# A change to a kernel

A Trainium2 kernel in raw Bass. Each change is traced through the code before it is run; then its result is given, and at the end why.

## The inputs

From the reference program:

~~~python
D_MODEL = 1024
BATCH = 1
SEQ = 256
DEPTH = 2
DEC_BATCH = 1
DEC_SEQ = 64
PAST_LEN = 256
CHUNK = 64
EPS = 1e-6
F32 = jnp.float32
D_RNN = 512
RNN_BLOCKS = 8
RNN_BLOCK = D_RNN // RNN_BLOCKS
CONV_W = 4
LRU_C = 8.0
D_POOL = 512
POOL_WINDOWS = (2, 4, 8, 16)
POOL_GROUPS = 4
POOL_GROUP = D_POOL // POOL_GROUPS
POOL_HIST = 15
N_HEADS = 8
HEAD_DIM = 64
ROT_DIM = HEAD_DIM // 4
ROPE_THETA = 500000.0
D_ATT = N_HEADS * 2 * HEAD_DIM
Q_BLOCK = 128
N_BRANCH = 3
IN_COLS = 2 * D_RNN + D_POOL + 3 * D_ATT + N_BRANCH * D_MODEL
PEER_HEADS = 8
D_KEY = 256
N_KEYS = 128
N_EXPERTS = N_KEYS * N_KEYS
PEER_TOPK = 16
PEER_BLOCK = 256
kernel_name = 'hybrid_rglru_pool_diffattn_peer_stream_step'
~~~

The reference program's inputs, by name, type and shape:

~~~text
x_prompt: float32 [1, 256, 1024]
x_sample: float32 [1, 64, 1024]
cache_k: float32 [2, 1, 256, 8, 2, 64]
cache_v: float32 [2, 1, 256, 8, 128]
state_conv: float32 [2, 1, 3, 512]
state_lru: float32 [2, 1, 512]
state_pool: float32 [2, 1, 15, 512]
norm1_g: float32 [2, 1024]
w_in: float32 [2, 1024, 7680]
conv_w: float32 [2, 4, 512]
conv_b: float32 [2, 512]
lru_wa: float32 [2, 8, 64, 64]
lru_ba: float32 [2, 512]
lru_wx: float32 [2, 8, 64, 64]
lru_bx: float32 [2, 512]
lru_L: float32 [2, 512]
pool_w: float32 [2, 4, 128, 128]
pool_scale: float32 [2, 512]
lam_q1: float32 [2, 64]
lam_k1: float32 [2, 64]
lam_q2: float32 [2, 64]
lam_k2: float32 [2, 64]
subln_g: float32 [2, 128]
proj_a: float32 [2, 512, 1024]
proj_b: float32 [2, 512, 1024]
proj_c: float32 [2, 1024, 1024]
w_out: float32 [2, 1024, 1024]
norm2_g: float32 [2, 1024]
peer_wq: float32 [2, 1024, 2048]
peer_subkeys: float32 [2, 2, 128, 128]
peer_u: float32 [2, 16384, 1024]
peer_v: float32 [2, 16384, 1024]
final_g: float32 [1024]
~~~

## The kernel

This version passes the check below. Parts that the changes do not touch are left out, as marked.

~~~python
from contextlib import ExitStack
import numpy as np
import concourse.bass as bass
from concourse import mybir
F32 = mybir.dt.float32
U32 = mybir.dt.uint32
ALU = mybir.AluOpType
ACT = mybir.ActivationFunctionType
AX_X = mybir.AxisListType.X
P = 128
DEPTH, D_MODEL, SEQ, DEC_SEQ, PAST = 2, 1024, 256, 64, 256
TOK = SEQ + DEC_SEQ
TILES = 3
TOKD = TILES * P
KC = D_MODEL // P
D_RNN = D_POOL = 512
RC = D_RNN // P
CONV_W, POOL_HIST, CHUNK = 4, 15, 64
HEADS, HD = 8, 64
HW = 2 * HD
ROT = HD // 8
N_BRANCH = 3
COL_Q = 2 * D_RNN + D_POOL
COL_G = COL_Q + 3 * HEADS * HW
# ... lines 25 to 28 left out
FAR = -1e30
LOW = -3e38
SCALE = HD ** -0.5
# ... lines 32 to 37 left out
ROW = dict(conv_state=0, pool_state=3, lru_state=18, conv_w=19, conv_b=23, lru_ba=24, lru_bx=25,
# ... lines 39 to 87 left out
class Signal:
    def __init__(self, sem, per_layer, unit=1, start=0):
# ... lines 90 to 100 stand in the diff
    with ctx:
        def sb(name, shape, dt=F32):
            return ctx.enter_context(nc.sbuf_tensor(name, shape, dt))
        started = []
        def signal(name, per_layer, unit=1, start=0):
            s = Signal(ctx.enter_context(nc.semaphore(name)), per_layer, unit, start)
            if start:
                started.append(s)
            return s
        def landing(name, per_layer):
            return signal(name, per_layer, 16)
# ... lines 112 to 114 left out
            def cut(*shape, at=None):
                n = int(np.prod(shape))
                a = used[0] if at is None else at
                assert a + n <= size, (name, a, n)
                used[0] = a + n
                v = t[:, a:a + n]
                names = "abc"[:len(shape)]
                if len(shape) > 1:
                    v = v.rearrange(f"p ({' '.join(names)}) -> p {' '.join(names)}",
                                    **{names[i]: shape[i] for i in range(len(shape))})
                return v
            return cut
        X = sb("X", [P, TILES, D_MODEL])
        HT = sb("HT", [P, KC, TOKD])
# ... lines 129 to 132 left out
        cut = parts("YT_SALL", 16 * TOK)
# ... lines 134 to 139 left out
        cut = parts("WQKV_E", 2 * KC * 3 * HW)
        WQKV = cut(2, KC * 3 * HW)
        WQKV = [WQKV[:, i, :].rearrange("p (c n) -> p c n", c=KC) for i in range(2)]
# ... lines 143 to 149 left out
        cut = parts("MIX_RINGS", 8 * ROW_UV)
# ... lines 151 to 161 left out
        XQ = cut(RC, XQ_W)
# ... lines 163 to 182 stand in the diff
        LAMV = cut(4, HD)
        POOLW = cut(RC, P)
        PT = sb("PT", [P, RC, NROW])
# ... lines 186 to 194 left out
        neg_lam = sb("neg_lam", [P, 1])
        LCON = sb("LCON", [P, 3])
        SUBG = sb("SUBG", [P, 1])
        QS = sb("QS", [P, 2, TOKD])
        ident = sb("ident", [P, P])
# ... lines 200 to 206 stand in the diff
        rstd = sb("rstd", [P, TILES])
# ... lines 208 to 219 stand in the diff
        rec = sb("rec", [P, TILES, 2])
# ... lines 221 to 238 left out
        ps = ctx.enter_context(nc.psum_tensor("ps", [P, 8 * 512], F32))
        def bank(i, a=0, b=512):
            return ps[:, i * 512 + a:i * 512 + b]
        setup = signal("setup", 0)
        loaded_x = landing("loaded_x", 0)
        loaded_t = landing("loaded_t", 0)
        gain_in = landing("gain_in", 2)
# ... lines 246 to 252 stand in the diff
        par_ps = signal("par_ps", 2)
        par_sb = signal("par_sb", 2)
# ... lines 255 to 275 left out
        so_ready = signal("so_ready", 1)
# ... lines 277 to 293 stand in the diff
        pta_ps = signal("pta_ps", HEADS)
        ptb_ps = signal("ptb_ps", HEADS)
        pta_ev = signal("pta_ev", HEADS, start=1)
        ptb_ev = signal("ptb_ev", HEADS, start=1)
        att_done = signal("att_done", HEADS, start=1)
        cache_free = signal("cache_free", HEADS, start=2)
        o_ev = signal("o_ev", HEADS, start=1)
# ... lines 301 to 340 left out
        shifted = signal("shifted", 2)
# ... lines 342 to 347 stand in the diff
            def row(name, n=1):
                return rows[ROW[name]:ROW[name] + n, :]
# ... lines 350 to 381 left out
        def _(sp):
            for t in range(2):
                sp.dma_start(X[:, t, :], x_prompt[0, t * P:(t + 1) * P, :]).then_inc(loaded_x.sem, 16)
            sp.dma_start(X[0:CHUNK, 2, :], x_sample[0]).then_inc(loaded_x.sem, 16)
            sp.dma_start(X[CHUNK:P, 2, :], x_sample[0]).then_inc(loaded_x.sem, 16)
# ... lines 387 to 396 left out
            with sp.Fori(0, DEPTH) as l:
# ... lines 398 to 406 left out
                for dst, src in loads:
                    sp.dma_start(dst, src).then_inc(small_in.sem, 16)
                for u in range(1, 3 * HB):
# ... lines 410 to 428 stand in the diff
                sp.nop(nofuse=True)
                sp.dma_start(G, gains[bass.ds(l * 2 + 1, 1)].rearrange("a d -> (a d)").partition_broadcast(P))\
# ... lines 431 to 436 left out
                def half(i, src):
# ... lines 438 to 443 left out
                sp.wait_ge(*kv_stored.at(l, HEADS))
# ... lines 445 to 451 left out
                def chunk_weights(c):
                    dc = c // 2
                    for i in CHUNK_W[c % 2]:
# ... lines 455 to 459 left out
                        half(i, merge_w[l, i, BLOCK_OF[dc]]).then_inc(half_in[i].sem, 16)
# ... lines 461 to 489 left out
            sp.dma_start(y_sample[0], HN[2][0:DEC_SEQ, :]).then_inc(stored.sem, 16)
            sp.wait_ge(stored.sem, 3 * 16)
        @block.gpsimd
        def _(pool):
            for s in started:
                pool.sem_inc(s.sem, s.start)
            pool.memset(ident[:, :], 0.0).then_inc(setup.sem, 1)
            pool.memset(twins[:, :], 0.0).then_inc(setup.sem, 1)
            pool.memset(rows[:, :], 0.0).then_inc(setup.sem, 1)
# ... lines 499 to 512 left out
            pool.dma_start(ROTT[:, :, :, :], rot_table.rearrange("t p a r -> p t a r"))\
# ... lines 514 to 542 stand in the diff
                t, first = ORDER[n][0], GROUP * STEPS.index((n, 0))
                pool.wait_ge(*idx_ready.at(l, n + 1))
                for j in range(PICKS_T[t]):
                    p = first + j
                    r = SLOT_OF[p]
                    if NTH[p] == 0:
# ... lines 549 to 552 left out
                        if r == 10:
                            pool.wait_ge(*half_used[4].at(l, KC))
# ... lines 555 to 560 left out
                    pool.nop(nofuse=True)
# ... lines 562 to 570 stand in the diff
                                   (lru_prompt[l], ST_LP, 1), (lru_sample[l], ST_LS, 1)):
# ... lines 572 to 579 left out
        def _(pe):
            pe.wait_ge(setup.sem, 13)
            def norm_turn(l, n, tiles):
                for t in tiles:
                    pe.wait_ge(*hn_ready.at(l, n * TILES + t + 1))
                    for a in range(TURNS):
# ... lines 586 to 588 left out
                        for c in range(KC // TURNS):
                            i = pe.transpose(bank(TURN_BANK[n][t] + a, c * P, (c + 1) * P),
# ... lines 591 to 612 stand in the diff
                for c in range(KC):
# ... lines 614 to 713 left out
            def rest_scores(l, h):
                pe.wait_ge(*pq_ev.at(l, PH + h + 1))
                for k in range(2):
                    for t in range(2):
# ... lines 718 to 777 stand in the diff
                t = ORDER[STEPS[s][0]][0]
# ... lines 779 to 794 left out
            with pe.Fori(0, DEPTH) as l:
# ... lines 796 to 818 left out
                for c in range(RC):
                    for j, wt in enumerate((BDA, BDX)):
                        if c >= 1:
                            pe.wait_ge(*sig_ev.at(l, 2 * c - 1 + j))
                        pe.matmul(bank(6 + j, 0, XC_W), wt[:, c, :], XC[:, c, :],
# ... lines 824 to 830 stand in the diff
# ... lines 831 to 841 left out
# ... lines 842 to 852 stand in the diff
                for hh in range(HEADS):
# ... lines 854 to 860 stand in the diff
# ... lines 861 to 926 left out
        def _(act):
# ... lines 928 to 935 left out
            def turned(l, n, tiles):
                for t in tiles:
                    for a in range(TURNS):
                        act.wait_ge(*nt_ps.at(l, (n * TILES + t) * TURNS + a + 1))
# ... lines 940 to 973 stand in the diff
                act.activation(GEX[:, half, :], BSM[:, :], ACT.Exp, accum_out=GSM[:, half:half + 1])\
# ... lines 975 to 987 left out
            with act.Fori(0, DEPTH) as l:
# ... lines 989 to 1004 left out
                act.activation(LE[:, :], LD[:, :], ACT.Exp).then_inc(lam_exp.sem, 1)
# ... lines 1006 to 1008 left out
                act.activation(spt[:, 2, :], spt[:, 1, :], ACT.Ln, bias=1.0).then_inc(sp_ln.sem, 1)
# ... lines 1010 to 1012 left out
                for c in range(RC):
                    for j, (dst, row) in enumerate(((RG, "lru_ba"), (IG, "lru_bx"))):
                        act.wait_ge(*bd_ps.at(l, 2 * c + j + 1))
                        act.activation(dst[:, c, :], bank(6 + j, 0, XC_W), ACT.Sigmoid,
                                       bias=PT[:, c, ROW[row]:ROW[row] + 1]).then_inc(sig_ev.sem, 1)
# ... lines 1018 to 1025 left out
                act.drain().then_inc(decay.sem, 1)
# ... lines 1027 to 1043 stand in the diff
                def gates(u):
# ... lines 1045 to 1050 left out
                for hh in range(HEADS):
                    act.wait_ge(*yt_ps.at(l, hh + 1))
# ... lines 1053 to 1068 left out
                def first_queries(h):
                    act.wait_ge(*pq_ps.at(l, h + 1))
                    act.activation(QS[:, :, 0:P], two(bank(7, 0, 2 * P)), ACT.Copy).then_inc(pq_ev.sem, 1)
# ... lines 1072 to 1147 left out
        def _(dve):
            dve.wait_ge(setup.sem, 13)
            dve.wait_ge(loaded_x.sem, 4 * 16)
            def fence():
                dve.drain()
            def normed(l, n, t):
                dve.wait_ge(*sq_done.at(l, n * TILES + t + 1))
                dve.reciprocal(rstd[:, t:t + 1], sd[:, t:t + 1])
                fence()
# ... lines 1157 to 1205 stand in the diff
                dve.tensor_copy(STG, lists(t, h))
# ... lines 1207 to 1342 left out
            with dve.Fori(0, DEPTH) as l:
# ... lines 1344 to 1440 left out
                dve.tensor_copy(SO[:, :, ST_LS:ST_LS + 1], RG[:, :, XC_W - 1:XC_W])
# ... lines 1442 to 1453 stand in the diff
                dve.reciprocal(sso[:, :, :], rso[:, :, :])
# ... lines 1455 to 1459 left out
                for u in range(GB):
# ... lines 1461 to 1469 left out
                    dve.tensor_tensor(M0[:, u * UNIT:(u + 1) * UNIT], sg[0], sg[2], ALU.add).then_inc(m0_ev.sem, 1)
                for n in range(GB):
                    dve.wait_ge(*xa_ps.at(l, n + 1))
                    x = X[:, 0, n * UNIT:(n + 1) * UNIT]
                    dve.tensor_tensor(x, x, bank(n, 0, UNIT), ALU.add).then_inc(xa_ev.sem, 1)
# ... lines 1475 to 1520 left out
                normed(l + 1, 0, 2)
# ... lines 1522 to 1528 stand in the diff
_OUTS = [(1, 256, 1024), (1, 64, 1024),
         (2, 1, 256, 8, 2, 64), (2, 1, 256, 8, 128), (2, 1, 3, 512), (2, 1, 512), (2, 1, 15, 512),
         (2, 1, 64, 8, 2, 64), (2, 1, 64, 8, 128), (2, 1, 3, 512), (2, 1, 512), (2, 1, 15, 512)]
def constants():
# ... lines 1533 to 1539 stand in the diff
    lam = [0.8 - 0.6 * np.exp(-0.3 * l) for l in range(DEPTH)]
    lc = np.array([[x, 1.0 - x, l * N_EXPERTS] for l, x in enumerate(lam)], np.float32)
    return {"rot_table": rot, "pool_inv": pool_inv, "layer_consts": lc}
def kernel(**inputs):
# ... lines 1544 to 1549 left out
    rows = {"peer_uv": _np.concatenate([inputs["peer_u"], inputs["peer_v"]], axis=-1)}
# ... lines 1551 to 1555 left out
    rows["gains"] = _np.concatenate([*(inputs[n][l:l + 1] for l in range(DEPTH) for n in ("norm1_g", "norm2_g")),
                                     inputs["final_g"].reshape(1, D_MODEL)])
# ... lines 1558 to 1563 stand in the diff
        args.append(nc.dram_tensor(f"in_{name}_dram", a.shape, _mybir.dt.from_np(a.dtype), kind="ExternalInput").ap())
    for i, shape in enumerate(_OUTS):
# ... lines 1566 to 1569 left out
~~~

## The check

Each version is built for the chip and then run in the instruction-level simulator with its race detector on. The run must end, and the outputs must be finite and agree with the reference within bounds. A version can fail by a data race, a semaphore race, a deadlock, NaN or inf, wrong values, a read of memory that it has not written, or a refusal by the build. The simulator fills memory that was never written with NaN and refuses most reads of bytes that still belong to an earlier tile. The race detector takes semaphore waits and drains, with what follows from them, as order. Queue order serves between TensorE's matmuls and transposes, except in the row-tile case below; on another engine it does not order a compute instruction's write after an earlier compute instruction's read, whatever the distance. It also counts as data races, when nothing orders them, two engines on one PSUM bank and 32-partition quadrant, reads included; two matmuls from different row tiles of one tiling mode into one bank and quadrant; and two Pool instructions in which different Q7 cores both read or both write the same 16 partitions, the cores being counted from each operand's start partition. A wait on an engine's compute instruction covers its earlier compute instructions. Most reads of SBUF or PSUM bytes last written under another tensor's name are refused, padding included.

## Change 1, to the kernel above

~~~diff
--- before.py
+++ after.py
@@ -90,11 +90,12 @@
         self.sem, self.per_layer, self.unit, self.start = sem, per_layer, unit, start
     def at(self, l, n):
         return self.sem, (l * self.per_layer + n) * self.unit + self.start
-def build(nc, x_prompt, x_sample, cache_k, cache_v, state_conv, state_lru, state_pool,
+def build(nc, x_prompt, x_sample, cache_v, state_conv, state_lru, state_pool,
           w_in, conv_w, conv_b, lru_wa, lru_ba, lru_wx, lru_bx, lru_L,
           pool_w, pool_scale, lam_q1, lam_k1, lam_q2, lam_k2, subln_g,
           peer_subkeys,
           rot_table, pool_inv, layer_consts, peer_uv, gains, merge_w, out_w, query_w,
+          qkv_w, past_k,
           y_prompt, y_sample, k_prompt, v_prompt, conv_prompt, lru_prompt, pool_prompt,
           k_sample, v_sample, conv_sample, lru_sample, pool_sample):
     ctx = ExitStack()
@@ -163,20 +164,21 @@
         S1 = cut(RC, XQ_W)
         S2 = cut(RC, XQ_W)
         OALL = cut(TILES, HEADS, HW)
-        ZH = cut(2, TILES * 3 * HW)
-        ZH = [ZH[:, i, :].rearrange("p (t n) -> p t n", t=TILES) for i in range(2)]
+        ZH = cut(2, 2, 3 * HW)
+        ZH = [ZH[:, i] for i in range(2)]
+        ZS = cut(2, 3 * HW)
         SUMS = [(S1, S2)[c % 2][:, c, :] for c in range(RC)]
         POOL_PARTS = ((POOL_HIST, SEQ, 0), (XQ_S + POOL_HIST, DEC_SEQ, SEQ))
         MT = cut(KC, 2 * P, at=0)
         SGA = cut(2, N_BRANCH, UNIT, at=3 * ROW_UV)
         M0 = cut(D_MODEL, at=4 * ROW_UV)
         MT0 = cut(KC, P)
-        QT = cut(2, TOKD, at=0)
-        KT = cut(2 * PAST + P)
+        QT = cut(TOKD, at=0)
+        KT = cut(TOKD)
         PR = [cut(2, P), cut(2, 2 * P), cut(2, PAST + DEC_SEQ)]
         PC = [cut(P), cut(2 * P), cut(3 * P)]
         PTA = cut(3 * P)
-        PTB = cut(3 * P)
+        PTB = cut(3 * CHUNK)
         SQ = cut(TILES, HW)
         rows = cut(D_RNN, at=10672)
         SKR = cut(2, NK)
@@ -200,7 +202,7 @@
         twins = sb("twins", [P, P])
         eps_c = sb("eps_c", [P, 1])
         iota16 = sb("iota16", [P, TOPK])
-        ROTT = sb("ROTT", [P, TILES, 2, ROT])
+        ROTT = sb("ROTT", [P, TILES, 2, 2 * ROT])
         PINV = sb("PINV", [P, 4, TOK])
         ss = sb("ss", [P, TILES])
         sd = sb("sd", [P, TILES])
@@ -208,12 +210,12 @@
         sso = sb("sso", [P, TILES, HEADS])
         rso = sb("rso", [P, TILES, HEADS])
         CKV = GC[:, D_MODEL:ROW_UV].rearrange("p (i a t e) -> p i a t e", i=2, a=2, t=2)
-        CK = [CKV[:, i, 0] for i in range(2)]
+        CK = [CKV[:, i, 0].rearrange("p t e -> p (t e)") for i in range(2)]
         CV = [CKV[:, i, 1] for i in range(2)]
         DG = GC[:, D_MODEL:D_MODEL + N_DG * CHUNK].rearrange("p (n c) -> p n c", n=N_DG)
         SG = sb("SG", [P, N_BRANCH, REST])
         HOT = sb("HOT", [P, 2, TOPK * TOPK])
-        rot_a = sb("rot_a", [P, 4, TILES, 4, ROT])
+        rot_a = sb("rot_a", [P, 2, 2, 4, 2 * ROT])
         mxs = sb("mxs", [P, TILES, 2])
         nb = sb("nb", [P, TILES, 2])
         sme = sb("sme", [P, TILES, 2])
@@ -246,7 +248,7 @@
         gain_used = signal("gain_used", 2)
         w_in_slot = [landing(f"w_in_slot{i}", SLOT_USES[i]) for i in range(SLOTS)]
         w_used = [signal(f"w_used{i}", SLOT_USES[i], start=1) for i in range(SLOTS)]
-        qkv_in = [landing(f"qkv_in{i}", 3 * HEADS // 2) for i in range(2)]
+        qkv_in = [landing(f"qkv_in{i}", HEADS // 2) for i in range(2)]
         qkv_used = [signal(f"qkv_used{i}", HEADS // 2, start=1) for i in range(2)]
         cache_in = [landing(f"cache_in{i}", 2 * HEADS // 2) for i in range(2)]
         layer_done = signal("layer_done", 4, start=1)
@@ -277,17 +279,17 @@
         so_ps = signal("so_ps", 1)
         so_sb = signal("so_sb", 1)
         so_out = landing("so_out", 6)
-        z_ps = signal("z_ps", TILES * HEADS)
-        z_ev = signal("z_ev", TILES * HEADS)
-        rot_mul = signal("rot_mul", 4 * HEADS)
-        rot_done = signal("rot_done", 2 * HEADS, start=1)
-        kv_out = [landing(f"kv_out{i}", 4 * HEADS // 2) for i in range(2)]
+        z_ps = signal("z_ps", 6 * HEADS // 2)
+        z_ev = signal("z_ev", 5 * HEADS // 2)
+        rot_mul = signal("rot_mul", 2 * 3 * HEADS // 2)
+        rot_done = signal("rot_done", 2 * 3 * HEADS // 2)
+        kv_out = [landing(f"kv_out{i}", (6, 2)[i] * HEADS // 2) for i in range(2)]
         kv_stored = signal("kv_stored", HEADS, start=1)
         qt_ps = signal("qt_ps", HEADS)
-        qt_ev = signal("qt_ev", 2 * HEADS)
+        qt_ev = signal("qt_ev", HEADS)
         kt_ps = signal("kt_ps", HEADS)
         kt_ev = signal("kt_ev", HEADS)
-        s_ps = signal("s_ps", TILES * HEADS)
+        s_ps = signal("s_ps", 2 * TILES * HEADS)
         nb_ready = signal("nb_ready", TILES * HEADS)
         ex_done = signal("ex_done", 2 * TILES * HEADS, start=1)
         p_ready = signal("p_ready", TILES * HEADS)
@@ -342,6 +344,14 @@
         acc_clear = signal("acc_clear", TILES)
         y_ready = signal("y_ready", 0)
         stored = landing("stored", 0)
+        def turn(h, t):
+            return 5 * (h // 2) + (t if t == 2 else t + 3 * (h % 2))
+        def products(h, t):
+            n = turn(h, t)
+            return n + 1 + (n + 3) // 5
+        def scores(t, m):
+            a = ps[:, ((3, 7), (4, 6), (5, 2))[t][m] * 512:][:, 0:(P, 2 * P, PAST + DEC_SEQ)[t]]
+            return a if t < 2 else a[0:DEC_SEQ]
         def bcast(row):
             return row.partition_broadcast(P)
         def small_loads(l):
@@ -410,19 +420,18 @@
                     ff_unit(u)
                 sp.wait_ge(*nt_ev.at(l, TILES * TURNS))
                 sp.nop(nofuse=True)
-                with sp.Fori(0, HEADS // 2) as g:
+                for g in range(HEADS // 2):
                     for par in range(2):
                         h = g * 2 + par
-                        sp.wait_ge(*qkv_used[par].at(l, g))
-                        for part in range(3):
-                            col = COL_Q + part * HEADS * HW + h * HW
-                            sp.dma_start(
-                                WQKV[par][:, :, part * HW:(part + 1) * HW],
-                                w_in[l, :, bass.ds(col, HW)].rearrange("(c p) n -> p c n", p=P))\
-                                .then_inc(qkv_in[par].sem, 16)
+                        if g:
+                            sp.wait_ge(*z_ps.at(l, products(h - par, 2) if par == 0 else products(h - 2, 1)))
+                            sp.nop(nofuse=True)
+                        sp.dma_start(WQKV[par].rearrange("p c n -> p (c n)"), qkv_w[l, h]).then_inc(qkv_in[par].sem, 16)
+                    for par in range(2):
+                        h = g * 2 + par
                         sp.wait_ge(*cache_free.at(l, h - 1))
-                        sp.dma_start(CK[par], cache_k[l, 0, :, h].rearrange("(t p) m d -> p t (m d)", p=P))\
-                            .then_inc(cache_in[par].sem, 16)
+                        sp.nop(nofuse=True)
+                        sp.dma_start(CK[par], past_k[l, h]).then_inc(cache_in[par].sem, 16)
                         sp.dma_start(CV[par], cache_v[l, 0, :, h].rearrange("(t p) e -> p t e", p=P))\
                             .then_inc(cache_in[par].sem, 16)
                 sp.wait_ge(*gain_used.at(l, 1))
@@ -514,29 +523,46 @@
                 .then_inc(loaded_t.sem, 16)
             pool.dma_start(PINV[:, :, :], pool_inv.partition_broadcast(P)).then_inc(loaded_t.sem, 16)
             pool.wait_ge(loaded_t.sem, 2 * 16)
-            def rotary(l, h_before, par):
-                h = h_before * 2 + par
-                z = ZH[par][:, :, 0:2 * HW].rearrange("p t (m d) -> p t m d", m=4)
-                x1, x2 = z[:, :, :, 0:ROT], z[:, :, :, ROT:2 * ROT]
-                cos = ROTT[:, :, 0, :].unsqueeze(2).to_broadcast([P, TILES, 4, ROT])
-                sin = ROTT[:, :, 1, :].unsqueeze(2).to_broadcast([P, TILES, 4, ROT])
-                pool.wait_ge(*z_ev.at(l, h * TILES + TILES))
-                pool.wait_ge(*rot_done.at(l, h * 2))
-                for n, (a, b) in enumerate(((x1, cos), (x2, sin), (x2, cos), (x1, sin))):
-                    pool.tensor_tensor(rot_a[:, n], a, b, ALU.mult).then_inc(rot_mul.sem, 1)
-                pool.wait_ge(*rot_mul.at(l, h * 4 + 4))
-                pool.tensor_tensor(x1, rot_a[:, 0], rot_a[:, 1], ALU.subtract).then_inc(rot_done.sem, 1)
-                pool.tensor_tensor(x2, rot_a[:, 2], rot_a[:, 3], ALU.add).then_inc(rot_done.sem, 1)
-                pool.wait_ge(*rot_done.at(l, h * 2 + 2))
+            def rotate(l, n, z, table):
+                tiles = z.shape[1]
+                z = z[:, :, 0:2 * HW].rearrange("p t (m d) -> p t m d", m=4)
+                a = [rot_a[:, i, 0:tiles] for i in range(2)]
+                if n:
+                    pool.wait_ge(*rot_done.at(l, 2 * n))
+                    pool.nop(nofuse=True)
+                for i in range(2):
+                    factor = table[:, :, i, :].unsqueeze(2).to_broadcast([P, tiles, 4, 2 * ROT])
+                    pool.tensor_tensor(a[i], z[:, :, :, 0:2 * ROT], factor, ALU.mult).then_inc(rot_mul.sem, 1)
+                pool.wait_ge(*rot_mul.at(l, 2 * n + 2))
+                pool.nop(nofuse=True)
+                pool.tensor_tensor(z[:, :, :, 0:ROT], a[0][:, :, :, 0:ROT], a[1][:, :, :, ROT:2 * ROT], ALU.subtract)\
+                    .then_inc(rot_done.sem, 1)
+                pool.tensor_tensor(z[:, :, :, ROT:2 * ROT], a[0][:, :, :, ROT:2 * ROT], a[1][:, :, :, 0:ROT], ALU.add)\
+                    .then_inc(rot_done.sem, 1)
+            def rotary(l, h):
+                g, par = divmod(h, 2)
                 kcol, vcol = slice(HW, 2 * HW), slice(2 * HW, 3 * HW)
+                pool.wait_ge(*z_ev.at(l, turn(h, 1) + 1))
+                pool.nop(nofuse=True)
+                rotate(l, 3 * g + 2 * par, ZH[par], ROTT[:, 0:2])
+                if par == 0:
+                    pool.wait_ge(*z_ev.at(l, turn(h, 2) + 1))
+                    pool.nop(nofuse=True)
+                    rotate(l, 3 * g + 1, ZS[:, g % 2:g % 2 + 1, :], ROTT[:, 2:3])
+                pool.wait_ge(*rot_done.at(l, 2 * (3 * g + 2 * par) + (2 if par else 4)))
+                pool.nop(nofuse=True)
                 pool.dma_start(k_prompt[l, 0, :, h].rearrange("(t p) m d -> p t (m d)", p=P),
-                               ZH[par][:, 0:2, kcol]).then_inc(kv_out[par].sem, 16)
+                               ZH[par][:, :, kcol]).then_inc(kv_out[par].sem, 16)
                 pool.dma_start(v_prompt[l, 0, :, h].rearrange("(t p) e -> p t e", p=P),
-                               ZH[par][:, 0:2, vcol]).then_inc(kv_out[par].sem, 16)
-                pool.dma_start(k_sample[l, 0, :, h].rearrange("p m d -> p (m d)"),
-                               ZH[par][0:DEC_SEQ, 2, kcol]).then_inc(kv_out[par].sem, 16)
-                pool.dma_start(v_sample[l, 0, :, h], ZH[par][0:DEC_SEQ, 2, vcol]).then_inc(kv_out[par].sem, 16)
-                pool.wait_ge(*kv_out[par].at(l, h_before * 4 + 4))
+                               ZH[par][:, :, vcol]).then_inc(kv_out[par].sem, 16)
+                if par == 0:
+                    for i in range(2):
+                        r = slice(i * DEC_SEQ, (i + 1) * DEC_SEQ)
+                        pool.dma_start(k_sample[l, 0, :, h + i].rearrange("p m d -> p (m d)"), ZS[r, g % 2, kcol])\
+                            .then_inc(kv_out[par].sem, 16)
+                        pool.dma_start(v_sample[l, 0, :, h + i], ZS[r, g % 2, vcol]).then_inc(kv_out[par].sem, 16)
+                pool.wait_ge(*kv_out[par].at(l, (6, 2)[par] * (g + 1)))
+                pool.nop(nofuse=True)
                 pool.sem_inc(kv_stored.sem, 1)
             table = peer_uv.rearrange("l e d -> (l e) d")
             def gathers(l, n):
@@ -562,9 +588,8 @@
                     pool.indirect_dma_start(UV[r], None, table, bass.IndirectOffsetOnAxis(IDX[:, n % 2, j:j + 1], 0))\
                         .then_inc(uv_in[r].sem, 16)
             with pool.Fori(0, DEPTH) as l:
-                with pool.Fori(0, HEADS // 2) as g:
-                    for par in range(2):
-                        rotary(l, g, par)
+                for h in range(HEADS):
+                    rotary(l, h)
                 pool.wait_ge(*so_sb.at(l, 1))
                 for dst, at, n in ((conv_prompt[l, 0], ST_CP, CONV_HIST), (pool_prompt[l, 0], ST_PP, POOL_HIST),
                                    (conv_sample[l, 0], ST_CS, CONV_HIST), (pool_sample[l, 0], ST_PS, POOL_HIST),
@@ -591,22 +616,30 @@
                                              HN[t][:, (a * KC // TURNS + c) * P:(a * KC // TURNS + c + 1) * P],
                                              ident[:, :])
                         i.then_inc(nt_ps.sem, 1)
-            def qkv(l, h, par, tiles):
-                for t in tiles:
-                    if t == 0:
-                        pe.wait_ge(*qkv_in[par].at(l, (h - par) // 2 * 3 + 3) if isinstance(h, int)
-                                   else (qkv_in[par].sem, (l * (3 * HEADS // 2) + (h[0] * 3 + 3)) * 16))
-                    n = None
-                    hh = h if isinstance(h, int) else h[0] * 2 + h[1]
-                    b = (par * TILES + t) % 2
-                    if not (isinstance(h, int) and h == 0 and t < 2):
-                        pe.wait_ge(*z_ev.at(l, hh * TILES + (t - 1)))
-                    for c in range(KC):
-                        i = pe.matmul(bank(b, 0, 3 * HW), HT[:, c, t * P:(t + 1) * P], WQKV[par][:, c, :],
+            def qkv(l, h, t, cs=range(KC)):
+                n, par = turn(h, t), h % 2
+                if cs[0] == 0:
+                    pe.wait_ge(*qkv_in[par].at(l, h // 2 + 1))
+                    if t == 2:
+                        pe.nop(nofuse=True)
+                        pe.wait_ge(*qkv_in[1].at(l, h // 2 + 1))
+                    if n >= 2:
+                        pe.nop(nofuse=True)
+                        pe.wait_ge(*z_ev.at(l, n - 1))
+                    pe.nop(nofuse=True)
+                for c in cs:
+                    if t < 2:
+                        i = pe.matmul(bank(n % 2, 0, 3 * HW), HT[:, c, t * P:(t + 1) * P], WQKV[par][:, c, :],
                                       start=c == 0, stop=c == KC - 1)
-                    i.then_inc(z_ps.sem, 1)
-                    if t == TILES - 1:
-                        pe.drain().then_inc(qkv_used[par].sem, 1)
+                        if c == KC - 1:
+                            i.then_inc(z_ps.sem, 1)
+                    else:
+                        for k in range(2):
+                            i = pe.matmul(bank(n % 2, 0, 3 * HW)[k * CHUNK:(k + 1) * CHUNK],
+                                          HT[:, c, SEQ:SEQ + DEC_SEQ], WQKV[k][:, c, :],
+                                          start=c == 0, stop=c == KC - 1, skip_group_check=True)
+                            if c == KC - 1:
+                                i.then_inc(z_ps.sem, 1)
             def gate(l, u, b):
                 pe.wait_ge(*sga_ev.at(l, u * N_BRANCH + (b + 1 - N_BRANCH)))
                 pe.wait_ge(*w_in_slot[b].at(l, FF_USES[b] + u + 1))
@@ -718,60 +751,92 @@
                         i = pe.matmul(bank(5 + 2 * (h % 2), (2 * k + t) * P, (2 * k + t + 1) * P),
                                       QS[:, k, t * P:(t + 1) * P], SKT[:, k, :], start=True, stop=True)
                 i.then_inc(sc_ps.sem, 1)
-            def head(l, g, par, nxt):
-                h = g * 2 + par
+            def head(l, h):
+                g, par = divmod(h, 2)
                 z = ZH[par]
-                pe.wait_ge(*rot_done.at(l, h * 2 + 2))
+                zs = ZS[:, g % 2, :]
+                half = slice(par * DEC_SEQ, (par + 1) * DEC_SEQ)
+                pe.wait_ge(*rot_done.at(l, 2 * (3 * g + 2 * par + 1)))
+                pe.nop(nofuse=True)
                 pe.wait_ge(*ex_done.at(l, h * 2 * TILES))
-                for t in range(TILES):
+                pe.nop(nofuse=True)
+                for t in range(2):
                     i = pe.transpose(bank(2, t * P, (t + 1) * P), z[:, t, 0:HW], ident[:, :])
-                i.then_inc(qt_ps.sem, 1)
+                if par:
+                    i.then_inc(qt_ps.sem, 1)
                 pe.wait_ge(*pta_ev.at(l, h))
-                for t in range(TILES):
-                    pe.transpose(bank(3, t * P, (t + 1) * P), z[:, t, HW:2 * HW], ident[:, :])
-                pe.wait_ge(cache_in[par].sem, (l * HEADS + (g * 2 + 2)) * 16)
+                pe.nop(nofuse=True)
                 for t in range(2):
-                    i = pe.transpose(bank(5, t * P, (t + 1) * P), CK[par][:, t, :], ident[:, :])
-                i.then_inc(kt_ps.sem, 1)
-                if nxt:
-                    qkv(l, nxt, 1 - par, [0])
-                pe.wait_ge(*qt_ev.at(l, h * 2 + 2))
+                    i = pe.transpose(bank(3, t * P, (t + 1) * P), z[:, t, HW:2 * HW], ident[:, :])
+                if par:
+                    i.then_inc(kt_ps.sem, 1)
+                else:
+                    pe.wait_ge(*rot_done.at(l, 2 * (3 * g + 2)))
+                    pe.nop(nofuse=True)
+                    pe.transpose(bank(2, 2 * P, 3 * P), zs[:, 0:HW], ident[:, :]).then_inc(qt_ps.sem, 1)
+                    pe.transpose(bank(3, 2 * P, 3 * P), zs[:, HW:2 * HW], ident[:, :]).then_inc(kt_ps.sem, 1)
+                if h + 1 < HEADS:
+                    qkv(l, h + 1, 0, range(KC // 2))
+                pe.wait_ge(*qt_ev.at(l, h + 1))
+                pe.nop(nofuse=True)
                 pe.wait_ge(*kt_ev.at(l, h + 1))
+                pe.nop(nofuse=True)
                 pe.wait_ge(*ptb_ev.at(l, h))
+                pe.nop(nofuse=True)
+                pe.wait_ge(*o_ev.at(l, h))
+                pe.nop(nofuse=True)
+                d = [slice(m * HD, (m + 1) * HD) for m in range(2)]
                 for t in range(2):
-                    n = (t + 1) * P
                     for m in range(2):
-                        out = bank(4 if t == 0 else 6, m * n, (m + 1) * n)
-                        i = pe.matmul(out, QT[:, m, t * P:(t + 1) * P], KT[:, 0:n], start=True, stop=True)
-                    i.then_inc(s_ps.sem, 1)
-                for m in range(2):
-                    i = pe.matmul(bank(5 if m == 0 else 2, 0, PAST + DEC_SEQ), QT[:, m, 2 * P:3 * P],
-                                  KT[:, SEQ:SEQ + PAST + DEC_SEQ], start=True, stop=True)
-                i.then_inc(s_ps.sem, 1)
-                if nxt:
-                    qkv(l, nxt, 1 - par, [1, 2])
+                        pe.matmul(scores(t, m), QT[d[m], t * P:(t + 1) * P], KT[d[m], 0:(t + 1) * P],
+                                  start=True, stop=True, skip_group_check=True).then_inc(s_ps.sem, 1)
+                pe.wait_ge(*cache_in[par].at(l, 2 * g + 2))
+                pe.nop(nofuse=True)
+                for past in (1, 0):
+                    for m in range(2):
+                        i = pe.matmul(scores(2, m)[:, slice(0, PAST) if past else slice(PAST, PAST + DEC_SEQ)],
+                                      QT[d[m], SEQ + par * DEC_SEQ:SEQ + (par + 1) * DEC_SEQ],
+                                      CK[par][d[m], :] if past else
+                                      KT[d[m], SEQ + par * DEC_SEQ:SEQ + (par + 1) * DEC_SEQ],
+                                      start=True, stop=True, skip_group_check=True)
+                        if not past:
+                            i.then_inc(s_ps.sem, 1)
+                if h + 1 < HEADS:
+                    qkv(l, h + 1, 0, range(KC // 2, KC))
+                    qkv(l, h + 1, 1)
+                    if par:
+                        qkv(l, h + 1, 2)
                 else:
                     gate(l, 0, 0)
                 for t in range(2):
                     pe.wait_ge(*p_ready.at(l, h * TILES + t + 1))
+                    pe.nop(nofuse=True)
                     for c in range(t + 1):
                         i = pe.transpose(bank(3, (t + c) * P, (t + c + 1) * P), PC[t][:, c * P:(c + 1) * P],
                                          ident[:, :])
                 i.then_inc(pta_ps.sem, 1)
                 pe.wait_ge(*p_ready.at(l, h * TILES + 3))
+                pe.nop(nofuse=True)
+                own, past = (2, (0, 1)) if par == 0 else (0, (1, 2))
                 for c in range(3):
-                    i = pe.transpose(bank(4, c * P, (c + 1) * P), PC[2][:, c * P:(c + 1) * P], ident[:, :])
+                    i = pe.transpose(bank(4, c * CHUNK, (c + 1) * CHUNK), PC[2][0:DEC_SEQ, c * P:(c + 1) * P],
+                                     ident[0:DEC_SEQ, 0:DEC_SEQ])
                 i.then_inc(ptb_ps.sem, 1)
-                pe.wait_ge(*o_ev.at(l, h))
                 pe.wait_ge(*pta_ev.at(l, h + 1))
-                v = [z[:, t, 2 * HW:3 * HW] for t in range(TILES)]
+                pe.nop(nofuse=True)
+                v = [z[:, t, 2 * HW:3 * HW] for t in range(2)]
                 pe.matmul(bank(7, 0, P), PTA[:, 0:P], v[0], start=True, stop=True)
                 pe.matmul(bank(7, P, 2 * P), PTA[:, P:2 * P], v[0], start=True, stop=False)
                 pe.matmul(bank(7, P, 2 * P), PTA[:, 2 * P:3 * P], v[1], start=False, stop=True)
                 pe.wait_ge(*ptb_ev.at(l, h + 1))
-                for c, vv in enumerate((CV[par][:, 0, :], CV[par][:, 1, :], v[2])):
-                    i = pe.matmul(bank(7, 2 * P, 3 * P), PTB[:, c * P:(c + 1) * P], vv,
-                                  start=c == 0, stop=c == 2)
+                pe.nop(nofuse=True)
+                for n, c in enumerate((own, *past)):
+                    w = PTB[:, c * CHUNK:(c + 1) * CHUNK]
+                    to = bank(7, 2 * P, 3 * P)[0:DEC_SEQ]
+                    if n == 0:
+                        pe.matmul(to, w[half], zs[half, 2 * HW:3 * HW], start=True, stop=False, skip_group_check=True)
+                    else:
+                        i = pe.matmul(to, w, CV[par][:, n - 1, :], start=False, stop=n == 2, skip_group_check=True)
                 i.then_inc(att_done.sem, 1)
                 pe.drain().then_inc(cache_free.sem, 1)
             def experts(l, s):
@@ -824,7 +889,8 @@
                                   start=True, stop=True).then_inc(bd_ps.sem, 1)
                 ff(5)
                 pe.wait_ge(*par_sb.at(l, 2))
-                qkv(l, 0, 0, range(TILES))
+                for t in range(TILES):
+                    qkv(l, 0, t)
                 pe.wait_ge(*d_ready.at(l, 1))
                 pe.wait_ge(*ff_ev.at(l, 12))
                 for c in range(RC):
@@ -842,11 +908,8 @@
                 pe.wait_ge(*pl_ev.at(l, RC))
                 pe.wait_ge(*so_sb.at(l, 1))
                 pe.nop(nofuse=True)
-                with pe.Fori(0, HEADS // 2 - 1) as g:
-                    head(l, g, 0, (g, 1))
-                    head(l, g, 1, (g + 1, 0))
-                head(l, HEADS // 2 - 1, 0, (HEADS // 2 - 1, 1))
-                head(l, HEADS // 2 - 1, 1, None)
+                for h in range(HEADS):
+                    head(l, h)
                 gate(l, 0, 1)
                 gate(l, 0, 2)
                 pe.wait_ge(*on_ready.at(l, 1))
@@ -854,7 +917,8 @@
                     if hh >= 2:
                         pe.wait_ge(*yt_ev.at(l, hh - 1))
                     for t in range(TILES):
-                        i = pe.transpose(bank(6 + hh % 2, t * P, (t + 1) * P), OALL[:, t, hh, :], ident[:, :])
+                        n = P if t < 2 else DEC_SEQ
+                        i = pe.transpose(bank(6 + hh % 2, t * P, t * P + n), OALL[0:n, t, hh, :], ident[0:n, 0:n])
                     i.then_inc(yt_ps.sem, 1)
                 pe.wait_ge(*yt_ev.at(l, HEADS))
                 pe.nop(nofuse=True)
@@ -940,34 +1004,37 @@
                         act.activation(HT[:, a * KC // TURNS:(a + 1) * KC // TURNS, t * P:(t + 1) * P],
                                        bank(TURN_BANK[n][t] + a).rearrange("p (c k) -> p c k", k=P), ACT.Copy)\
                             .then_inc(nt_ev.sem, 1)
-            def z_out(l, g, par, tiles):
-                h = g * 2 + par
-                for t in tiles:
-                    if t == 0 and not (isinstance(g, int) and g == 0):
-                        act.wait_ge(*att_done.at(l, g * 2 + (par - 1)))
-                        act.wait_ge(*kv_stored.at(l, g * 2 + (par - 1)))
-                    act.wait_ge(*z_ps.at(l, h * TILES + t + 1))
-                    act.activation(ZH[par][:, t, :], bank((par * TILES + t) % 2, 0, 3 * HW), ACT.Copy)\
-                        .then_inc(z_ev.sem, 1)
-            def head(l, g, par, nxt):
-                h = g * 2 + par
+            def z_out(l, h, t):
+                g, par = divmod(h, 2)
+                if t == 0 and h >= 2:
+                    act.wait_ge(*att_done.at(l, h - 1))
+                    act.nop(nofuse=True)
+                    act.wait_ge(*kv_stored.at(l, h - 1))
+                    act.nop(nofuse=True)
+                act.wait_ge(*z_ps.at(l, products(h, t)))
+                act.nop(nofuse=True)
+                act.activation(ZH[par][:, t, :] if t < 2 else ZS[:, g % 2, :], bank(turn(h, t) % 2, 0, 3 * HW), ACT.Copy)\
+                    .then_inc(z_ev.sem, 1)
+            def head(l, h):
+                g, par = divmod(h, 2)
                 act.wait_ge(*qt_ps.at(l, h + 1))
-                for m in range(2):
-                    d = slice(m * HD, (m + 1) * HD)
-                    act.activation(QT[d, m, :], bank(2, 0, TOKD)[d], ACT.Copy).then_inc(qt_ev.sem, 1)
-                if nxt is not None:
-                    z_out(l, *nxt, [0])
+                act.nop(nofuse=True)
+                n = SEQ if par else TOKD
+                act.activation(QT[:, 0:n], bank(2, 0, n), ACT.Copy).then_inc(qt_ev.sem, 1)
                 for t in range(TILES):
                     act.wait_ge(*nb_ready.at(l, h * TILES + t + 1))
-                    n = P * (t + 1) if t < 2 else PAST + DEC_SEQ
+                    act.nop(nofuse=True)
+                    r = P if t < 2 else DEC_SEQ
                     for m in range(2):
-                        src = (bank(4, m * n, (m + 1) * n), bank(6, m * n, (m + 1) * n),
-                               bank(5 if m == 0 else 2, 0, n))[t]
-                        act.activation(PR[t][:, m, :], src, ACT.Exp, bias=nb[:, t, m:m + 1], scale=SCALE,
-                                       accum_out=sme[:, t, m:m + 1]).then_inc(ex_done.sem, 1)
-                if nxt is not None:
-                    z_out(l, *nxt, [1, 2])
+                        act.activation(PR[t][0:r, m, :], scores(t, m), ACT.Exp, bias=nb[0:r, t, m:m + 1], scale=SCALE,
+                                       accum_out=sme[0:r, t, m:m + 1]).then_inc(ex_done.sem, 1)
+                if h + 1 < HEADS:
+                    z_out(l, h + 1, 0)
+                    z_out(l, h + 1, 1)
+                    if par:
+                        z_out(l, h + 1, 2)
                 act.wait_ge(*pta_ps.at(l, h + 1))
+                act.nop(nofuse=True)
                 act.activation(PTA, bank(3, 0, 3 * P), ACT.Copy).then_inc(pta_ev.sem, 1)
             def exponents(l, unit, half):
                 act.wait_ge(*best_ready.at(l, unit + 1))
@@ -1027,17 +1094,15 @@
                 ff(5)
                 act.wait_ge(*oma.at(l, 1))
                 act.activation(RG[:, :, :], RG[:, :, :], ACT.Sqrt).then_inc(root.sem, 1)
-                z_out(l, 0, 0, range(TILES))
+                for t in range(TILES):
+                    z_out(l, 0, t)
                 for c in range(RC):
                     act.wait_ge(*pl_ps.at(l, c + 1))
                     act.activation(YT[:, RC + c, :], bank(4 + c % 2, 0, TOK), ACT.Copy,
                                    scale=PT[:, c, ROW["pool_scale"]:ROW["pool_scale"] + 1])\
                         .then_inc(pl_ev.sem, 1)
-                with act.Fori(0, HEADS // 2 - 1) as g:
-                    head(l, g, 0, (g, 1))
-                    head(l, g, 1, (g + 1, 0))
-                head(l, HEADS // 2 - 1, 0, (HEADS // 2 - 1, 1))
-                head(l, HEADS // 2 - 1, 1, None)
+                for h in range(HEADS):
+                    head(l, h)
                 act.wait_ge(*sso_ready.at(l, 1))
                 act.activation(rso[:, :, :], sso[:, :, :], ACT.Sqrt, bias=eps_c[:, :], scale=1.0 / HW)\
                     .then_inc(sso_root.sem, 1)
@@ -1157,49 +1222,57 @@
                 dve.wait_ge(*gain_in.at(l, n + 1))
                 dve.scalar_tensor_tensor(out=HN[t], in0=X[:, t, :], scalar=rstd[:, t:t + 1],
                                          in1=G, op0=ALU.mult, op1=ALU.mult).then_inc(hn_ready.sem, 1)
-            def head(l, g, par):
-                h = g * 2 + par
+            def head(l, h):
+                par = h % 2
                 dve.wait_ge(*kt_ps.at(l, h + 1))
-                dve.tensor_copy(KT[:, 0:SEQ], bank(3, 0, SEQ))
-                dve.tensor_copy(KT[:, 2 * SEQ:2 * SEQ + P], bank(3, SEQ, SEQ + P))
-                dve.tensor_copy(KT[:, SEQ:2 * SEQ], bank(5, 0, PAST))
-                dve.drain().then_inc(kt_ev.sem, 1)
+                dve.nop(nofuse=True)
+                n = SEQ if par else TOKD
+                dve.tensor_copy(KT[:, 0:n], bank(3, 0, n)).then_inc(kt_ev.sem, 1)
                 for t in range(TILES):
-                    dve.wait_ge(*s_ps.at(l, h * TILES + t + 1))
+                    dve.wait_ge(*s_ps.at(l, (h * TILES + t + 1) * 2))
+                    dve.nop(nofuse=True)
+                    r = P if t < 2 else DEC_SEQ
                     if t < 2:
                         n = P * (t + 1)
-                        maps = bank(4 if t == 0 else 6, 0, 2 * n).rearrange("p (m k) -> p m k", m=2)
-                        dve.memset(maps[0:CHUNK, :, n - CHUNK:n], FAR)
+                        for m in range(2):
+                            dve.memset(scores(t, m)[0:CHUNK, n - CHUNK:n], FAR)
                         fence()
-                        dve.tensor_reduce(mxs[:, t, :], maps, AX_X, ALU.max)
-                    else:
-                        for m in range(2):
-                            dve.tensor_reduce(mxs[:, t, m:m + 1], bank(5 if m == 0 else 2, 0, PAST + DEC_SEQ),
-                                              AX_X, ALU.max)
+                    for m in range(2):
+                        dve.tensor_reduce(mxs[0:r, t, m:m + 1], scores(t, m), AX_X, ALU.max)
                     fence()
-                    dve.tensor_scalar(nb[:, t, :], mxs[:, t, :], -SCALE, None, ALU.mult)\
+                    dve.tensor_scalar(nb[0:r, t, :], mxs[0:r, t, :], -SCALE, None, ALU.mult)\
                         .then_inc(nb_ready.sem, 1)
                 for t in range(TILES):
+                    r = P if t < 2 else DEC_SEQ
                     n = P * (t + 1) if t < 2 else PAST + DEC_SEQ
                     dve.wait_ge(*ex_done.at(l, h * 2 * TILES + 2 * t + 2))
-                    dve.reciprocal(rec[:, t, :], sme[:, t, :])
+                    dve.nop(nofuse=True)
+                    dve.reciprocal(rec[0:r, t, :], sme[0:r, t, :])
                     fence()
-                    dve.tensor_tensor(rec[:, t, 1:2], rec[:, t, 1:2], neg_lam[:, :], ALU.mult)
-                    dve.tensor_scalar(PC[t][:, 0:n], PR[t][:, 0, :], rec[:, t, 0:1], None, ALU.mult)
+                    dve.tensor_tensor(rec[0:r, t, 1:2], rec[0:r, t, 1:2], neg_lam[0:r, :], ALU.mult)
+                    if t < 2 or par == 0:
+                        spans = [(PC[t][0:r, 0:n], 0, n)]
+                    else:
+                        spans = [(PC[2][0:r, P:P + PAST], 0, PAST), (PC[2][0:r, DEC_SEQ:P], PAST, n)]
+                    for to, a, b in spans:
+                        dve.tensor_scalar(to, PR[t][0:r, 0, a:b], rec[0:r, t, 0:1], None, ALU.mult)
                     fence()
-                    dve.scalar_tensor_tensor(out=PC[t][:, 0:n], in0=PR[t][:, 1, :], scalar=rec[:, t, 1:2],
-                                             in1=PC[t][:, 0:n], op0=ALU.mult, op1=ALU.add)
+                    for to, a, b in spans:
+                        dve.scalar_tensor_tensor(out=to, in0=PR[t][0:r, 1, a:b], scalar=rec[0:r, t, 1:2],
+                                                 in1=to, op0=ALU.mult, op1=ALU.add)
                     dve.drain().then_inc(p_ready.sem, 1)
                 dve.wait_ge(*ptb_ps.at(l, h + 1))
-                dve.tensor_copy(PTB[:, :], bank(4, 0, 3 * P)).then_inc(ptb_ev.sem, 1)
+                dve.nop(nofuse=True)
+                dve.tensor_copy(PTB[:, :], bank(4, 0, 3 * CHUNK)).then_inc(ptb_ev.sem, 1)
                 dve.wait_ge(*att_done.at(l, h + 1))
-                dve.tensor_copy(OALL[:, :, h, :], bank(7, 0, 3 * P).rearrange("p (t e) -> p t e", t=TILES))\
-                    .then_inc(o_ev.sem, 1)
-                fence()
-                o = OALL[:, :, bass.ds(h, 1), :].rearrange("p t a e -> p t (a e)")
+                dve.nop(nofuse=True)
+                dve.tensor_copy(OALL[:, 0:2, h, :], bank(7, 0, 2 * P).rearrange("p (t e) -> p t e", t=2))
+                dve.tensor_copy(OALL[0:DEC_SEQ, 2, h, :], bank(7, 2 * P, 3 * P)[0:DEC_SEQ])
+                dve.drain().then_inc(o_ev.sem, 1)
+                o = OALL[:, :, h, :]
                 dve.tensor_tensor(SQ, o, o, ALU.mult)
                 fence()
-                dve.tensor_reduce(sso[:, :, bass.ds(h, 1)].rearrange("p t a -> p (t a)"), SQ, AX_X, ALU.add)
+                dve.tensor_reduce(sso[:, :, h], SQ, AX_X, ALU.add)
             def lists(t, h):
                 return SALL0[:, 2 * h:2 * h + 2, :] if t == 0 else SALL12[:, t - 1, 2 * h:2 * h + 2, :]
             def best_keys(t, h):
@@ -1442,12 +1515,10 @@
                 dve.drain().then_inc(so_ready.sem, 1)
                 dve.wait_ge(*so_ps.at(l, 1))
                 dve.tensor_copy(SOT[:, :], bank(6)).then_inc(so_sb.sem, 1)
-                dve.memset(PC[2][:, PAST + DEC_SEQ:3 * P], 0.0)
-                dve.memset(QT[HD:P, 0, :], 0.0)
-                dve.memset(QT[0:HD, 1, :], 0.0)
-                with dve.Fori(0, HEADS // 2) as g:
-                    for par in range(2):
-                        head(l, g, par)
+                dve.memset(PC[2][0:DEC_SEQ, PAST + DEC_SEQ:3 * P], 0.0)
+                dve.memset(OALL[DEC_SEQ:P, 2], 0.0)
+                for h in range(HEADS):
+                    head(l, h)
                 fence()
                 dve.drain().then_inc(sso_ready.sem, 1)
                 dve.wait_ge(*sso_root.at(l, 1))
@@ -1522,7 +1593,7 @@
                 dve.drain().then_inc(gain_used.sem, 1)
                 dve.wait_ge(*layer_done.at(l, 4))
             dve.drain().then_inc(y_ready.sem, 1)
-_INS = ['x_prompt', 'x_sample', 'cache_k', 'cache_v', 'state_conv', 'state_lru', 'state_pool',
+_INS = ['x_prompt', 'x_sample', 'cache_v', 'state_conv', 'state_lru', 'state_pool',
         'w_in', 'conv_w', 'conv_b', 'lru_wa', 'lru_ba', 'lru_wx', 'lru_bx', 'lru_L',
         'pool_w', 'pool_scale', 'lam_q1', 'lam_k1', 'lam_q2', 'lam_k2', 'subln_g',
         'peer_subkeys']
@@ -1533,7 +1604,8 @@
     pos = np.concatenate([np.arange(SEQ), PAST + np.arange(DEC_SEQ), PAST + np.arange(DEC_SEQ)])
     inv = np.float32(500000.0) ** (-np.arange(ROT, dtype=np.float32) / np.float32(ROT))
     ang = pos.astype(np.float32)[:, None] * inv.astype(np.float32)[None, :]
-    rot = np.stack([np.cos(ang), np.sin(ang)], axis=1).astype(np.float32).reshape(TILES, P, 2, ROT)
+    rot = np.stack([np.cos(ang), np.sin(ang)], axis=1).astype(np.float32).reshape(TILES, P, 2, 1, ROT)
+    rot = np.concatenate([rot, rot], axis=3).reshape(TILES, P, 2, 2 * ROT)
     t = np.concatenate([np.arange(SEQ), PAST + np.arange(DEC_SEQ)])
     counts = np.stack([np.minimum(t + 1, w) for w in (2, 4, 8, 16)])
     pool_inv = (1.0 / counts).astype(np.float32)
@@ -1558,6 +1630,9 @@
     rows["merge_w"] = _np.stack([blocks(w) for w in (*gates, proj_ab, inputs["proj_c"])], axis=1)
     rows["out_w"] = blocks(inputs["w_out"])
     rows["query_w"] = blocks(inputs["peer_wq"])
+    w = inputs["w_in"][:, :, COL_Q:COL_G].reshape(DEPTH, KC, P, 3, HEADS, HW)
+    rows["qkv_w"] = w.transpose(0, 4, 2, 1, 3, 5).reshape(DEPTH, HEADS, P, KC * 3 * HW)
+    rows["past_k"] = inputs["cache_k"][:, 0].transpose(0, 2, 3, 4, 1).reshape(DEPTH, HEADS, HW, PAST)
     for name, a in [(n, inputs[n]) for n in _INS] + list(constants().items()) + list(rows.items()):
         a = _np.ascontiguousarray(a)
         arrays[f"in_{name}_dram"] = a
~~~

### Trace

**Step 1. Hunks in order.**
- `build`: drops `cache_k`, adds `qkv_w` and `past_k`.
- Cuts: `ZH` becomes two tiles per parity; `ZS` is new; `QT`, `KT` and `PTB` shrink.
- `ROTT` doubles its last axis, `rot_a` is reshaped, `CK` is flattened to [128, 256].
- Signals: new counts for `qkv_in`, `z_ev`, `rot_mul`, `rot_done`, `kv_out`, `qt_ev`, `s_ps`; new helpers `turn`, `products`, `scores`.
- SP: one weight DMA per head, gated on `z_ps` instead of `qkv_used`; the loop over `g` is unrolled.
- Pool: `rotate`/`rotary` with a paired sample tile.
- PE: `qkv` per turn in banks 0/1; `head` over banks 2 to 7; 64-row transposes of `OALL`.
- ACT: `z_out` and `head` follow the turns; DVE: `head` uses 64 partitions for tile 2, and `OALL` is cleared in its upper half.
- Constants and host: duplicated rotary table, `qkv_w`, `past_k`.

**Step 2. Space.** Old `ZH` was 2 × 3 × 384 = 2304 elements. New `ZH` is 2 × 2 × 384 = 1536 and `ZS` is 768, again 2304, so later cuts keep their offsets. `QT` falls from 768 to 384, `KT` from 640 to 384, `PTB` from 384 to 192. `rows` is placed by `at=10672`. Nothing grows in these cuts.

**Step 3. Turn arithmetic.** `turn(0,·)` = 0, 1, 2; `turn(1,·)` = 3, 4; `turn(2,·)` = 5, 6, 7. Turn 2 increments `z_ps` twice (k = 0, 1), so the totals after turns 0 to 4 are 1, 2, 4, 5, 6. `products` gives n + 1 + (n+3)//5: 1, 2, 4, 5, 6. For turn 7 it gives 8 + 2 = 10. The total is 24 per layer, which is `6 * HEADS // 2`. The counts agree. `z_ev` is 20 per layer, which is `5 * HEADS // 2`.

**Step 4. Banks 0 and 1.** Could a turn overwrite a bank not yet copied out? Turn n uses bank n % 2 and waits `z_ev.at(l, n - 1)`, which covers turns 0 to n−2. Turn 3 waits for 2, and turn 1 was the last user of bank 1. Closed for n ≥ 2.

**Step 5. The paired sample product.** `bank(n % 2, 0, 3 * HW)[k * CHUNK:(k + 1) * CHUNK]` puts head h on quadrants 0 and 1, and head h+1 on 2 and 3. The Trainium skill's PSUM page makes the zero region bank × written quadrants, so interleaved `start` flags do not clear each other. These are column tiles with one row tile, so the row-tile hazard is absent. This product reads `WQKV[0]` and `WQKV[1]`, and both are waited for through `qkv_in[par]` and `qkv_in[1]`.

**Step 6. Weight loads on SP.** The lines are:

`if g:` / `sp.wait_ge(*z_ps.at(l, products(h - par, 2) if par == 0 else products(h - 2, 1)))`

followed by the DMA into `WQKV[par]`, which raises `qkv_in[par]` by 16.

Which product must be finished before `WQKV[0]` is replaced? For h = 2 it is the last use by head 0, turn 2, count 4. What does the expression give? With par = 0, `h - par` is h itself, so it is `products(2, 2)` = 10.

Trip g = 0, layer 0: no wait. Heads 0 and 1 are loaded, and `qkv_in[0]` and `qkv_in[1]` reach 16. The cache waits are `cache_free.at(0, -1)` = 1 and `at(0, 0)` = 2, both met by `start=2`.

Trip g = 1, par 0: SP waits `z_ps >= 10`. Count 10 needs turns 5, 6 and 7, which are head 2's own products.

PE side: turns 0, 1, 2 bring `z_ps` to 4. `head(0)` issues turns 3 and 4, bringing it to 6. `head(1)` then calls `qkv(l, 2, 0, range(KC // 2))`, whose first line is `pe.wait_ge(*qkv_in[0].at(l, 2))`, that is 32. Only the DMA behind SP's wait can raise `qkv_in[0]` from 16 to 32. SP waits for 10 with the count at 6, and PE waits for 32 with the count at 16. This is a cycle.

**Step 7. Can anything break the cycle?** `z_ps` is incremented in printed code only in `qkv`, and every later turn sits behind the blocked PE wait on one queue. `qkv_in` is incremented only by that SP DMA among the printed lines; nothing printed suggests another loader. The par = 1 arm is right: `products(1, 1)` = 6 is head 1's last use of `WQKV[1]`, but it stands behind the blocked wait on the same queue. Layer 1 is never reached. The cycle does not depend on timing.

**Step 8. Could something fail before it?** Pool rotation of head 0: `rotate` 0 and 1 bring `rot_done` to 4, and PE waits 2 and then 4. Both products go into `rot_a`, the wait `rot_mul` 2n + 2 follows, and the two results go to disjoint columns of `z`. `rotate` 1 waits `rot_done` 2 before reusing `rot_a`. In `rotary(l, 1)`, n = 2 needs 4. Ordered.

**Step 9. Scores.** The m = 0 and m = 1 operands sit on partitions 0:64 and 64:128, so they are different row tiles. `scores` gives banks (3,7), (4,6), (5,2), so the two row tiles never share a bank. Bank 3 is free through `kt_ev`, bank 2 through `qt_ev`, bank 7 through `o_ev`, bank 4 through `ptb_ev`. `s_ps` counts two per tile, and DVE waits for `(h * TILES + t + 1) * 2`, so its FAR memset follows both matmuls.

**Step 10. Probabilities and outputs.** `PC[2]` for par = 0 holds past in columns 0:256 and own in 256:320, with the rest cleared. PE takes own from chunk 2, rows 0:64, against `zs[0:64]`. The group in bank 7 starts with a 64-row matmul after tile 1's group has stopped, so cleared bits harm nothing. `OALL[DEC_SEQ:P, 2]` is cleared before `SQ` reads it. `mxs`, `nb`, `sme` and `rec` are confined to 64 rows for tile 2.

**Step 11. Build legality.** `past_k[l, h]` is [128, 256], as is `CK[par]`. `qkv_w[l, h]` is [128, 3072], as is the flattened `WQKV[par]`. The changed matmul widths are at most 384 fp32, within one bank. GpSimd has no PSUM operand. No refusal shows in the printed lines.

**Step 12. Forecast.** The certain fault is step 6: loading head 2's weights waits for a product that needs those weights. It is met on every schedule, in layer 0 at `head(1)`. The places reached earlier closed, so no race or bad value is expected ahead of it. The run should stall with SP on `z_ps` and PE on `qkv_in[0]`.

Verdict before the run: it deadlocks (chance of passing: 2 in 100).

### Result

The version deadlocked.

~~~text
DeadlockException: Deadlock detected!
simulate(): machine quiescent with 5 timeline(s) still parked — deadlock:
  Core 0: PE waits for SP, SP waits for PE.
  The program has branches, so an instruction said to be still to come may never run.
  Core 0: PE is stuck at I-4042 (EventSemaphore, just before kernel.py:632): qkv_in0 (Sem115) is 16 and must be >= 32. SP I-188 (DMACopy, kernel.py:429) adds 16 on each pass of its loop, and SP is stuck in that loop at I-225; 3 more instructions would add to it.
  Core 0: SP is stuck at I-225 (EventSemaphore, just before kernel.py:429): z_ps (Sem149) is 6 and must be >= 10. PE I-3860 (Matmult, kernel.py:632) adds 1 on each pass of its loop, and PE is stuck in that loop at I-4042; 23 more instructions would add to it.
  Core 0: ACT is stuck at I-8708 (EventSemaphore, just before kernel.py:1029): nb_ready (Sem161) is 3 and must be >= 4. DVE I-11098 (TensorScalarPtr, kernel.py:1243) adds 1 on each pass of its loop, and DVE is stuck in that loop at I-11170; 23 more instructions would add to it.
  Core 0: DVE is stuck at I-11170 (EventSemaphore, just before kernel.py:1238): s_ps (Sem160) is 6 and must be >= 8. PE I-3968 (Matmult, kernel.py:791) adds 1 on each pass of its loop, and PE is stuck in that loop at I-4042; 47 more instructions would add to it.
  Core 0: PL is stuck at I-1039 (EventSemaphore, just before kernel.py:535): z_ev (Sem150) is 5 and must be >= 7. ACT I-8645 (Activation, kernel.py:1016) adds 1 on each pass of its loop, and ACT is stuck in that loop at I-8708; 19 more instructions would add to it.
~~~

## Trying a fix

Step 6 of the trace found this fault. SP's `z_ps` wait for 10, against 6, is `products(2, 2)`, while PE needs `qkv_in0` at 32, against 16. The par 0 arm must name head 0's last use instead, `products(0, 2)` = 4. ACT, DVE and Pool follow PE.

~~~diff
--- before.py
+++ after.py
@@ -425,5 +425,5 @@
                         h = g * 2 + par
                         if g:
-                            sp.wait_ge(*z_ps.at(l, products(h - par, 2) if par == 0 else products(h - 2, 1)))
+                            sp.wait_ge(*z_ps.at(l, products(h - 2, 2) if par == 0 else products(h - 2, 1)))
                             sp.nop(nofuse=True)
                         sp.dma_start(WQKV[par].rearrange("p c n -> p (c n)"), qkv_w[l, h]).then_inc(qkv_in[par].sem, 16)
~~~

For heads 2, 4 and 6 the even arm now waits for 4, 10 and 16, each reached before PE needs the new weights; the odd arm waits for 6, 12 and 18. Both products of the paired turn are counted, so `WQKV[0]` is not replaced under a read. No space or increment changes. The remaining risk is a fault in later heads or in layer 1 that the stall hid; the counts recounted there close. Chance of passing: 84 in 100.

The patched version passed the check.

The run confirms that naming head 0's paired turn in the even arm lets every head and both layers finish with values within bounds; the patched version was not run on a chip. The patch cures the fault. The even arm waits one matmul past the last read of `WQKV[0]`, since count 4 is raised by the paired turn's last product from `WQKV[1]`; it gives up no part of the change. Apart from its definition no printed line uses `qkv_used` any longer, so its two semaphores could be dropped if no left-out line uses them.

## Why change 1 failed

The rule is in the code: a reload has to wait for the last use by the buffer's previous user, never for a product that reads what the reload brings. Before the change SP waited on `qkv_used[par].at(l, g)`, raised by a PE drain after that previous user. A chip would hang as well (not run); the Trainium skill's page on debugging hangs names unsatisfiable semaphore waits as a usual cause.

The trace in hindsight. The forecast was right, and step 6 decided it. One clause of step 10 is false past head 0: "with the rest cleared". The memset of `PC[2]` columns 320:384 runs once a layer, before the heads, and each odd head writes its past into columns 128:384, so from head 2 on those columns hold an odd head's values. That is harmless, because for par = 0 PE uses only rows 0:64 of chunk 2 in `PTB`, which come from columns 256:320. A clause of step 2 is false too, "so later cuts keep their offsets": the cuts without `at=` that follow `QT`, from `KT` to `SQ`, start lower because `QT` and `KT` shrink. That is harmless as well, as the patched version keeps those offsets and passes. The sizes of step 2 and the counts of step 3 recompute. Step 7 relied on no other loader of `qkv_in` in left-out lines; the message names SP's DMA as what adds to it and supports that. Steps 8 to 10 fit the stop, since no race or bad value was reported ahead of it. The patched version keeps those lines, so its pass bears them out in the simulator; on a chip, not run.

To carry over. When a buffer's reload gate changes from a "used" signal to a count of products, evaluate the count for each reload and check that it covers the last use by the buffer's previous user and needs no work that itself needs the reload.
